# A change to a kernel

A Trainium2 kernel in raw Bass. Each change is traced through the code before it is run; then its result is given, and at the end why.

## The inputs

From the reference program:

~~~python
D_MODEL = 1024
BATCH = 1
SEQ = 256
DEPTH = 1
N_META = 16
BLOCK_Q = 128
EPS = 1e-6
MLA_HEADS = 8
MLA_Q_RANK = 256
MLA_KV_RANK = 256
MLA_NOPE_DIM = 64
MLA_ROPE_DIM = 32
MLA_V_DIM = 64
MLA_QK_DIM = MLA_NOPE_DIM + MLA_ROPE_DIM
ROPE_THETA = 10000.0
DIFF_HEADS = 4
DIFF_HEAD_DIM = 64
DIFF_V_DIM = 2 * DIFF_HEAD_DIM
DIFF_QK_WIDTH = DIFF_HEADS * 2 * DIFF_HEAD_DIM
DIFF_V_WIDTH = DIFF_HEADS * DIFF_V_DIM
NUM_BUCKETS = 32
MAX_DISTANCE = 128
_S1 = MLA_Q_RANK
_S2 = _S1 + MLA_KV_RANK
_S3 = _S2 + MLA_ROPE_DIM
_S4 = _S3 + DIFF_QK_WIDTH
_S5 = _S4 + DIFF_QK_WIDTH
IN_WIDTH = _S5 + DIFF_V_WIDTH
IN_SPLITS = (_S1, _S2, _S3, _S4, _S5)
MIX_WIDTH = MLA_HEADS * MLA_V_DIM + DIFF_V_WIDTH
PEER_HEADS = 8
PEER_N_KEYS = 128
PEER_N_EXPERTS = PEER_N_KEYS * PEER_N_KEYS
PEER_TOPK = 16
PEER_QUERY_DIM = 256
PEER_SUBKEY_DIM = PEER_QUERY_DIM // 2
PEER_CHUNK = 128
MEM_LEN = 256
HEAD_DIM = 64
CONV_CH = D_MODEL // 4
MOBA_WIDTH = D_MODEL // 2
GLA_WIDTH = D_MODEL // 4
def setup_inputs(seed=0):
    out = dict(first_inputs(seed))
    for name, value in second_inputs(seed + 1).items():
        if name != "x":
            out[name + "_2"] = value
    return out
def setup_inputs(seed=0):
    import zlib
    import numpy as np
    out = dict(_drawn_inputs(seed))
    spreads = {}
    factors = {'mla_q_norm': 5.27,
     'mla_kv_norm': 4.521,
     'mla_qk_norm_q': 5.222,
     'mla_qk_norm_k': 5.171,
     'sc_conv_b_2': 6.914,
     'gla_b_gate_2': 8.0,
     'gla_norm_g_2': 4.787,
     'norm_xattn_g_2': 8.0,
     'norm_mem_g_2': 8.0,
     'ffn_conv_b_2': 27.752,
     'norm_ffn_g_2': 8.0}
    for name, (base, spread) in spreads.items():
        noise = np.random.default_rng([zlib.crc32(name.encode()), seed]).standard_normal(out[name].shape)
        drawn = base * np.exp(spread * noise) if base else spread * noise
        out[name] = __import__('jax').numpy.asarray(drawn.astype(out[name].dtype))
    for name, factor in factors.items():
        out[name] = (out[name] * factor).astype(out[name].dtype)
    return out
~~~

## The kernel

This version passes the check below. Parts that the changes do not touch are left out, as marked.

~~~python
from contextlib import ExitStack
import math
import numpy as np
import concourse.bass as bass
from concourse import mybir
F32 = mybir.dt.float32
F32R = mybir.dt.float32r
BF16 = mybir.dt.bfloat16
U32 = mybir.dt.uint32
ALU = mybir.AluOpType
ACT = mybir.ActivationFunctionType
AX = mybir.AxisListType
P = 128
D = 1024
KT = D // P
NQ = 256
N_META = 16
NK = NQ + N_META
# ... lines 19 to 22 left out
QK, NOPE, ROPE, HEADS = 96, 64, 32, 8
DH = 4
# ... lines 25 to 27 left out
LINE = FAR + NQ + 1
# ... lines 29 to 32 left out
MH, GH, GDK, GDV, CHUNK = 8, 4, 32, 64, 64
NCH = NQ // CHUNK
# ... lines 35 to 38 left out
B_MEM = B_IN + 17
B_OUT = B_MEM + 4
# ... lines 41 to 46 left out
B_OUT2 = B_IN2 + 25
# ... lines 48 to 73 left out
class At:
    def __init__(self, first, i=0, stride=0):
        self.first, self.i, self.stride = first, i, stride
    def plus(self, k):
        return At(self.first + k, self.i, self.stride)
    def mod(self, m):
        assert self.stride % m == 0
        return self.first % m
    def div(self, m):
        assert self.stride % m == 0
        return self.value(self.first // m, self.stride // m)
    def value(self, first=None, stride=None):
        first = self.first if first is None else first
        stride = self.stride if stride is None else stride
        return first + self.i * stride if stride else first
def build(nc, dram):
    ctx = ExitStack()
    with ctx:
# ... lines 92 to 94 left out
        def sem(name):
            if name not in sems:
                sems[name] = ctx.enter_context(nc.semaphore(name))
            return sems[name]
# ... lines 99 to 102 left out
        res = sb("res", [P, KT, NQ])
        par = sb("par", [P, N_PARAMS])
        kept = sb("kept", [P, N_CONSTS_KEPT])
        ones = sb("ones", [P, P])
# ... lines 107 to 114 left out
        ps = ctx.enter_context(nc.psum_tensor("ps", [P, 8, 512], F32))
# ... lines 116 to 125 left out
        sq = area(KT * NK)
# ... lines 127 to 139 left out
        h_t = area(KT, NK)
# ... lines 141 to 164 left out
        map_of = area(2 * DH * 64)
# ... lines 166 to 169 left out
        rk = area(2, NK)
# ... lines 171 to 214 left out
        qd = area(NQ)
# ... lines 216 to 219 left out
        state = area(NCH, 256)
# ... lines 221 to 236 left out
        sub_r = rk[0:8, 0, 0:NQ]
# ... lines 238 to 261 left out
        scratch = nc.dram_tensor("bias_lines", (DH, P + 1, LINE), F32, kind="Internal").ap()
# ... lines 263 to 265 left out
        M_IN = 0
        M_OUT = M_IN + 17
        M_QUERY = M_OUT + KT
        M_PEER = M_QUERY + 2 * PH + EARLY
        M_IN2 = M_PEER
        M_OUT2 = M_IN2 + 25
        M_XQ = M_OUT2 + KT
        M_XO = M_XQ + 2
        M_FFN = M_XO + 2
        R_ATTN, R_MEM, R_PEER, R_MIX, R_XATTN, R_FFN, R_FINAL = range(7)
        DEFERRED = (R_MIX, R_XATTN, R_FFN)
# ... lines 277 to 282 left out
        for h in range(HEADS):
            units.append(dict(kind="mla", head=h, keys=NK, out=h))
        for h in range(DH):
            units.append(dict(kind="diff", head=h, map=0, keys=NK, out=None))
            units.append(dict(kind="diff", head=h, map=1, keys=NK, out=HEADS + h))
        for h in range(MH):
            units.append(dict(kind="moba", head=h, keys=NQ, out=HEADS + DH + h))
        for h in range(XH):
            units.append(dict(kind="xattn", head=h, keys=NQ, out=HEADS + DH + MH + h))
        U_MLA, U_DIFF, U_MOBA, U_X = (0, HEADS, HEADS + 2 * DH, HEADS + 2 * DH + MH)
# ... lines 293 to 311 left out
                    first = max(0, P * j - (units[u]["keys"] - NQ)) // 32 * 32
                yield j, min(P, units[u]["keys"] - P * j), first, at
                at += NQ - first
        def probs_width(u):
# ... lines 316 to 325 stand in the diff
        def rest_taken(n):
            owner = lo_owner(n.first)
            before = sum(lo_owner(k) == owner for k in range(n.first))
            per = sum(lo_owner(n.first + k) == owner for k in range(n.stride))
# ... lines 330 to 332 left out
        def _(sp):
# ... lines 334 to 338 left out
            def next_load(n):
                if B_MEM <= n.first - RING < B_OUT:
# ... lines 341 to 347 left out
                sp.wait_ge(sem("bank_free"), m.value())
# ... lines 349 to 398 left out
        def _(pool):
# ... lines 400 to 404 left out
            def los(a, b):
                for n in range(a, b):
                    if lo_owner(n) == "pool":
                        lo(At(n))
# ... lines 409 to 413 left out
            def add_squares(r, n):
                for k in range(1, KT - 1):
                    los(pool_at[0], n + k + 3)
                    pool_at[0] = max(pool_at[0], n + k + 3)
                    pool.wait_ge(sem("rms_squares"), KT * r + k + 1)
                    if squares_added[0]:
                        pool.wait_ge(sem("squares_added"), squares_added[0])
                    pool.tensor_tensor(sq[:, 0:NQ], sq[:, 0:NQ], sq[:, k * NQ:(k + 1) * NQ], ALU.add
# ... lines 422 to 434 left out
            pool.memset(ones[:, :], 1.0).then_inc(sem("ones_set"), 1)
# ... lines 436 to 441 left out
            pool.memset(map_of, 0.0)
            pool.memset(flat2(rk), 0.0)
# ... lines 444 to 446 left out
            los(B_IN, B_IN + 1)
            norm_lo(R_ATTN, NK)
            los(B_IN + 1, B_IN + 9)
# ... lines 450 to 452 left out
            pool.tensor_tensor(rope_a[:, :, 0:NQ], q_mla,
                               con("cos", QK, cst)[:, N_META:NK].unsqueeze(1).to_broadcast([QK, HEADS, NQ]),
                               ALU.mult).then_inc(sem("rope_cos"), 1)
            los(B_IN + 9, B_MEM)
            pool.wait_ge(sem("bias_loaded"), 16 * 2 * DH)
            pool.tensor_tensor(
                bias, bias, con("mask", at=cst).rearrange("p (t k) -> p t k", t=2).unsqueeze(1).to_broadcast([P, DH, 2, NK]),
                ALU.add).then_inc(sem("bias_ready"), 1)
            pool.wait_ge(sem("q_sum"), 1)
            pool.wait_ge(sem("k_sum"), 2)
            pool.memset(scores_sb[:, :, 0, P + N_META:2 * P], 0.0)
            normalise(U_MLA, U_MOBA)
            pool_at[0] = B_OUT
            add_squares(R_PEER, B_OUT)
            los(pool_at[0], B_QUERY + 2)
            norm_lo(R_PEER, NQ)
            los(B_QUERY + 2, B_QUERY + RING)
# ... lines 470 to 472 left out
            los(B_V, B_V + 2)
            def even(first, end):
# ... lines 475 to 479 left out
                los(first + RING * rounds, end)
            even(B_V + 2, B_IN2 + 2)
            even(B_IN2 + 2, B_OUT2 + 2)
            normalise(U_MOBA, U_X)
            pool_at[0] = B_OUT2 + 2
            add_squares(R_XATTN, B_OUT2)
            los(pool_at[0], B_XO)
            pool.wait_ge(sem("x_odd"), KT // 2 * operands(R_XATTN))
# ... lines 488 to 493 stand in the diff
            def hi(n):
                s = n.mod(RING)
                act.wait_ge(sem(f"raw_loaded{s}"), n.div(RING) * 16 + 16)
                if n.first >= RING:
# ... lines 498 to 505 left out
            def evacuate(n, m, dst, rows=P, T=NQ, scale=1.0):
                act.wait_ge(sem("block_used"), n + 1)
                act.activation(dst, ps[0:rows, m % 2, 0:T], ACT.Copy, scale=scale).then_inc(sem("bank_free"), 1)
            def squares(src, k, T, n=1):
                act.activation(sq[:, k * T:(k + n) * T], src, ACT.Square).then_inc(sem("rms_squares"), n)
            def sqrt_table():
                act.activation(eps[:, 5:6], eps[:, 4:5], ACT.Sqrt)
            def root(r, T, bank=2):
                act.wait_ge(sem("rms_sum"), r + 1)
                act.activation(rt[:, 0:T], ps[:, bank, 0:T], ACT.Sqrt, scale=1.0 / D, bias=E_MODEL).then_inc(sem("rms_root"), 1)
# ... lines 516 to 521 left out
            def gained_hi(r, gain, tiles):
                for k in tiles:
                    act.activation(x_k(0, k, NQ), res[:, k, :], ACT.Copy, scale=pcol(gain, k)).then_inc(sem("rms_hi"), 1)
            for c in range(4):
                at = slice(2 * c * NK, 2 * (c + 1) * NK)
                act.dma_start(flat2(h_t)[:, at], dram["h_t"][:, at]).then_inc(sem(f"h_loaded{c}"), 16)
# ... lines 528 to 532 left out
            for c in range(4):
                act.wait_ge(sem(f"h_loaded{c}"), 16)
                squares(flat2(h_t)[:, 2 * c * NK:2 * (c + 1) * NK], 2 * c, NK, 2)
# ... lines 536 to 549 left out
            def evacuate_in(j):
# ... lines 551 to 556 left out
                elif 5 <= j < 9:
                    act.activation(dq_sq[:, j - 5, :], b[:, N_META:NK], ACT.Square)
                    ins = act.activation(dqn[:, j - 5, :], b[:, N_META:NK], ACT.Copy, scale=pcol("dq"))
# ... lines 560 to 564 left out
                ins.then_inc(sem("bank_free"), 1)
            def lat_squares(w):
                src, n = ((proj[:, 0:2, N_META:NK], NQ), (proj[:, 2:4, :], NK))[w]
                act.wait_ge(sem("bank_free"), M_IN + 2 * w + 2)
                act.activation(lat_sq[:, w * 2 * NQ:w * 2 * NQ + 2 * n].rearrange("p (a b) -> p a b", a=2), src,
# ... lines 570 to 579 left out
            def k_out(w):
                act.wait_ge(sem("k_product"), w + 1)
                act.activation(sq[0:NOPE, 4 * w * NK:4 * (w + 1) * NK].rearrange("p (h n) -> p h n", h=4),
# ... lines 583 to 594 left out
            act.wait_ge(sem("rms_sum"), R_MEM + 1)
# ... lines 596 to 607 left out
            act.activation(xf[0:QK, 0:HEADS * NQ], banks(4, 4)[0:QK, :], ACT.Square).then_inc(sem("q_squares"), 1)
            evacuate_in(6)
            act.wait_ge(sem("line_stored"), 16 * DH)
            for h in range(DH):
                for t in range(2):
                    start = FAR - N_META - P * t
                    src = skewed[h, start:start + P * (LINE - 1)].rearrange("(p j) -> p j", j=LINE - 1)[:, 0:NK]
                    act.dma_start(bias[:, h, t, :], src).then_inc(sem("bias_loaded"), 16)
# ... lines 616 to 626 left out
            act.activation(rk[0:8, 0, :], ps[0:8, 3, 0:NK], ACT.Sqrt, scale=1.0 / QK, bias=E_MODEL[0:8]).then_inc(sem("k_root"), 1)
# ... lines 628 to 635 left out
            act.activation(rk[0:8, 1, :], ps[0:8, 3, 0:NK], ACT.Sqrt, scale=1.0 / 64, bias=E_MODEL[0:8]).then_inc(sem("k_root"), 1)
# ... lines 637 to 652 left out
            def soft(u):
                act.wait_ge(sem("max_ready"), u + 1)
                kind, h = units[u]["kind"], units[u]["head"]
                for t in range(2):
                    n = seen(u, t)
                    s = scores_sb[:, u % 3, t, 0:n]
                    src = ps[:, 2 + 2 * (u % 2) + t, 0:n] if kind == "xattn" else s
# ... lines 660 to 662 left out
            def probs_out(u):
# ... lines 664 to 666 left out
                act.activation(probs_t[:, o % 2, 0:n], ps[:, 6, 0:n], ACT.Copy).then_inc(sem("probs_ready"), 1)
            def head_out(u):
                kind, h, o = units[u]["kind"], units[u]["head"], units[u]["out"]
                act.wait_ge(sem("out_done"), o + 1)
                if kind == "diff":
                    act.activation(sq[:, h * NQ:(h + 1) * NQ], ps[:, out_bank(o), 0:NQ], ACT.Square).then_inc(sem("sub_squares"), 1)
                    dst, src = o_diff[:, h, :], ps[:, out_bank(o), 0:NQ]
                else:
                    rows = slice(64 * (h % 2), 64 * (h % 2) + 64)
                    dst, src = x_k(0, out_tile(kind, h), NQ)[rows], ps[rows, out_bank(o), 0:NQ]
                act.activation(dst, src, ACT.Copy).then_inc(sem("y_hi"), 1)
            def mix_hi():
                act.wait_ge(sem("block_used"), B_OUT2)
# ... lines 680 to 702 left out
            act.activation(sub_r, ps[0:8, 0, 0:NQ], ACT.Sqrt, scale=1.0 / (P * (1 - LAMBDA_INIT) ** 2),
                           bias=E_SUB[0:8]).then_inc(sem("sub_root"), 1)
            memory_out(3)
            for h in range(DH):
                act.wait_ge(sem("sub_ready"), h + 1)
                act.activation(x_k(0, 4 + h, NQ), xf[:, h * NQ:(h + 1) * NQ], ACT.Copy).then_inc(sem("sub_hi"), 1)
            his(B_OUT + 4)
            for j in range(KT):
                his(B_OUT + j + 4)
                act.wait_ge(sem("bank_free"), M_OUT + j + 1)
# ... lines 713 to 722 left out
                act.activation(a_out[:, c.mod(RING), :], ps[:, m.mod(2), 0:NQ], ACT.Gelu).then_inc(sem("bank_free"), 1)
# ... lines 724 to 809 left out
            act.wait_ge(sem("bank_free"), M_IN2 + 7)
            act.activation(flat2(silu_o), flat2(proj2[:, 22:24, :]), ACT.Silu).then_inc(sem("silu_ready"), 1)
            act.wait_ge(sem("gla_turned"), 1)
            act.activation(flat2(v_gla), banks(2, 2)[0:CHUNK, :], ACT.Copy).then_inc(sem("gla_v"), 1)
            act.activation(flat2(kend_t), ps[0:CHUNK, 4, :], ACT.Copy).then_inc(sem("gla_v"), 1)
# ... lines 815 to 828 left out
            for j in range(KT):
# ... lines 830 to 832 left out
                act.wait_ge(sem("bank_free"), M_OUT2 + j + 1)
# ... lines 834 to 843 left out
                act.wait_ge(sem("bank_free"), M_XO + b + 1)
# ... lines 845 to 852 left out
                    act.wait_ge(sem("bank_free"), p.value(M_FFN + 2 * p.first + half + 1, 2 * p.stride))
# ... lines 854 to 883 left out
        def _(dve):
# ... lines 885 to 895 left out
            def los(upto):
                while ahead[0] < min(upto, N_BLOCKS):
                    if lo_owner(ahead[0]) == "dve":
                        lo(At(ahead[0]))
                    ahead[0] += 1
# ... lines 901 to 925 left out
            dve.tensor_copy(rel_rep, rel_in.unsqueeze(2).to_broadcast([BUCKETS, DH, P])).then_inc(sem("rel_ready"), 1)
# ... lines 927 to 946 left out
            def latent_norm(w):
                src, dst, n, gain = ((proj[:, 0:2, N_META:NK], cqn, NQ, "qn"), (proj[:, 2:4, :], ckvn, NK, "kvn"))[w]
# ... lines 949 to 959 left out
            dve.wait_ge(sem("bank_free"), M_IN + 5)
# ... lines 961 to 971 left out
            dve.tensor_tensor(q_mla, q_mla, rope_a[:, :, 0:NQ], ALU.add).then_inc(sem("q_ready"), 1)
# ... lines 973 to 977 left out
            dve.tensor_tensor(rope_k, rope_k, rope_kc, ALU.add).then_inc(sem("rope_k_ready"), 1)
            los(B_IN + 14)
            dve.wait_ge(sem("k_root"), 1)
            dve.reciprocal(rk[0:8, 0, :], rk[0:8, 0, :]).then_inc(sem("k_inverse"), 1)
# ... lines 982 to 994 left out
            dve.reciprocal(rk[0:8, 1, :], rk[0:8, 1, :]).then_inc(sem("k_inverse"), 1)
# ... lines 996 to 1004 left out
            def soft_in(u):
# ... lines 1006 to 1008 left out
                src = [ps[:, b + t, 0:seen(u, t)] for t in range(2)]
# ... lines 1010 to 1015 left out
                if x["kind"] == "mla":
                    mask = con("mask", at=cst).rearrange("p (t k) -> p t k", t=2)
                    for t in range(2):
                        ins = dve.tensor_tensor_reduce(s[t], src[t], mask[:, t, 0:seen(u, t)], 1.0, -3.0e38, ALU.add, ALU.max, m[:, t:t + 1])
                    ins.then_inc(sem("scores_read"), 1)
                    dve.wait_ge(sem("scores_read"), u + 1)
# ... lines 1022 to 1024 left out
                if x["kind"] == "diff":
                    if u == U_DIFF:
                        dve.wait_ge(sem("bias_ready"), 1)
                    for t in range(2):
                        ins = dve.scalar_tensor_tensor(out=s[t], in0=src[t], scalar=rq[:, 1, t, 2 * h + x["map"]:2 * h + x["map"] + 1],
                                                       in1=bias[:, h, t, 0:seen(u, t)], op0=ALU.mult, op1=ALU.add)
                elif x["kind"] == "moba":
                    rel = con("rel", at=cst2).rearrange("p (t k) -> p t k", t=2)
                    for t in range(2):
                        ins = dve.scalar_tensor_tensor(out=s[t], in0=rel[:, t, 0:seen(u, t)], scalar=2.0 ** (-8.0 * (h + 1) / MH),
                                                       in1=src[t], op0=ALU.mult, op1=ALU.add)
                if x["kind"] == "xattn":
                    step(dve.tensor_reduce(m, ps[:, b:b + 2, 0:NQ], AX.X, ALU.max))
                else:
                    ins.then_inc(sem("scores_read"), 1)
                    dve.wait_ge(sem("scores_read"), u + 1)
# ... lines 1041 to 1052 left out
            def combine(u):
                dve.wait_ge(sem("row_inverse"), u + 1)
                dve.wait_ge(sem("probs_normed"), u)
                for t in range(2):
                    n = seen(u, t)
                    s = scores_sb[:, u % 3, t, 0:n]
                    ins = dve.scalar_tensor_tensor(out=s, in0=s, scalar=row_inv[:, u % 3, t:t + 1], in1=scores_sb[:, (u - 1) % 3, t, 0:n],
                                                   op0=ALU.mult, op1=ALU.add)
                ins.then_inc(sem("probs_normed"), 1)
            def finish(u):
# ... lines 1063 to 1065 left out
                rows = slice(64 * (x["head"] % 2), 64 * (x["head"] % 2) + 64)
                k = out_tile(x["kind"], x["head"])
                dve.wait_ge(sem("y_hi"), o + 1)
                dve.tensor_tensor(x_k(1, k, NQ)[rows], ps[rows, out_bank(o), 0:NQ], x_k(0, k, NQ)[rows].bitcast(F32),
                                  ALU.subtract).then_inc(sem("y_ready"), 1)
            def mix_lower():
                for w, (src, a) in enumerate(((conv_y, 0), (y_gla, 6))):
                    dve.wait_ge(sem("mix_hi"), w + 1)
                    dve.tensor_tensor(x_op[:, 1, a * NQ:(a + 2) * NQ], flat2(src), x_op[:, 0, a * NQ:(a + 2) * NQ].bitcast(F32),
                                      ALU.subtract).then_inc(sem("mix_lo"), 1)
            def attention(a, b, begun=0, inverted=0):
                before = None
                for s, p, o in walk(a, b):
# ... lines 1079 to 1087 left out
                    if s == OUT_LO_AT:
                        los(B_OUT + 1)
                    if s == U_MOBA + 2:
                        los(B_OUT2 + 2)
                    if s == U_MOBA + 4:
                        mix_lower()
                    if s == U_X + 2:
                        los(B_XO + 2)
                finish(before)
            soft_in(U_MLA)
            for t in range(3):
                rows = min(P, NK - P * t)
# ... lines 1100 to 1105 stand in the diff
                dve.wait_ge(sem("sub_hi"), h + 1)
                dve.tensor_tensor(x_k(1, 4 + h, NQ), xf[:, h * NQ:(h + 1) * NQ], x_k(0, 4 + h, NQ).bitcast(F32), ALU.subtract
                                  ).then_inc(sem("y_ready"), 1)
            dve.wait_ge(sem("y_hi"), HEADS + DH)
# ... lines 1110 to 1125 stand in the diff
                for half in range(2):
                    at = slice(8 * half, 8 * half + 8)
                    for t in range(2):
                        ins = dve.max(vals(t)[:, at], src(t) if half == 0 else rest_(t))
                    step(ins)
                    for t in range(2):
                        ins = dve.max_index(idx(t)[:, at].bitcast(U32), vals(t)[:, at], src(t) if half == 0 else rest_(t))
                    if half == 0:
                        for t in range(2):
                            ins = dve.match_replace(rest_(t), vals(t)[:, at], src(t), -3.0e38)
                        step(ins)
                return ins
            for j in range(2 * PH):
# ... lines 1139 to 1141 left out
                if j % 2:
                    h = j // 2
                    dve.wait_ge(sem("key_scores_read"), j + 1)
                    for t in range(2):
                        ins = dve.tensor_tensor(cand[:, t, :].rearrange("p (a b) -> p a b", a=TOPK),
                                                top_v[:, t, j - 1, :].unsqueeze(2).to_broadcast([P, TOPK, TOPK]),
                                                top_v[:, t, j, :].unsqueeze(1).to_broadcast([P, TOPK, TOPK]), ALU.add)
# ... lines 1149 to 1161 left out
            for half in range(2):
                for t in range(2):
# ... lines 1164 to 1167 left out
                    ins = dve.tensor_reduce(expert[:, half, t].rearrange("p a b -> p (a b)"), hits, AX.X, ALU.add)
                    step(ins)
            dve.wait_ge(sem("soft_exp"), 1)
            step(dve.tensor_reduce(soft_s.rearrange("p a b -> p (a b)"), soft_hk, AX.X, ALU.add))
# ... lines 1172 to 1230 left out
                dve.wait_ge(sem("bank_free"), M_PEER - RING + 1 + c)
# ... lines 1232 to 1251 left out
            def add_sum(r):
                for b in range(4):
# ... lines 1254 to 1257 left out
                    two = flat2(res[:, 2 * b:2 * b + 2, :])
                    dve.tensor_tensor(two, ps[:, 4 + b, :], two, ALU.add).then_inc(sem("res_ready"), 1)
                    if r == 0 and b:
                        gained_lo(R_MIX, "mix", range(2 * b - 2, 2 * b))
            los(B_IN2 + 2)
# ... lines 1263 to 1265 left out
            def evacuate_in2(j):
                while at_in2[0] <= j:
                    k = at_in2[0]
                    los(B_IN2 + k + 3)
# ... lines 1270 to 1273 left out
                                             ).then_inc(sem("bank_free"), 1)
# ... lines 1275 to 1281 left out
            for n in range(NCH):
                c = slice(CHUNK * n, CHUNK * n + CHUNK)
                ins = dve.tensor_tensor_scan(csum[:, c], ones[:, 0:CHUNK], log_a[:, c], 0.0, ALU.mult, ALU.add)
# ... lines 1285 to 1287 left out
            dve.wait_ge(sem("bank_free"), M_IN2 + 3)
            dve.scalar_tensor_tensor(out=qd, in0=proj2[:, 18, :], scalar=GDK ** -0.5, in1=e_pos, op0=ALU.mult, op1=ALU.mult)
# ... lines 1290 to 1292 left out
            step(dve.memset(state[:, 0, :], 0.0))
# ... lines 1294 to 1296 left out
            dve.tensor_tensor(a_gla.rearrange("p h n c -> p h (n c)").rearrange("p h (n c) -> p h n c", n=NCH),
                              ps[0:CHUNK, 4:8, 0:NQ].rearrange("p h (n c) -> p h n c", n=NCH),
                              con("gmask", CHUNK, cst2).unsqueeze(1).unsqueeze(1).to_broadcast([CHUNK, GH, NCH, CHUNK]),
                              ALU.mult).then_inc(sem("gla_a"), 1)
            for n in range(NCH - 1):
                dve.wait_ge(sem("gla_update"), n + 1)
                step(dve.tensor_tensor(upd[:, n, :], ps[:, 2 + n % 2, 0:256], con("gblk", at=cst2), ALU.mult))
                ins = dve.scalar_tensor_tensor(out=state[:, n + 1, :], in0=state[:, n, :], scalar=decay[:, n:n + 1],
                                               in1=upd[:, n, :], op0=ALU.mult, op1=ALU.add)
# ... lines 1306 to 1324 left out
            dve.wait_ge(sem("bank_free"), M_IN2 + 17)
            step(dve.tensor_tensor(flat2(conv_u), flat2(proj2[:, 2:4, :]), flat2(proj2[:, 4:6, :]), ALU.mult))
            for t in range(2):
                w = [pcol("scw", 3 * t + j) for j in range(3)]
                step(dve.tensor_scalar(conv_y[:, t, :], conv_u[:, t, :], w[2], pcol("scb", t), ALU.mult, ALU.add))
                for back in (1, 2):
                    step(dve.scalar_tensor_tensor(out=conv_y[:, t, back:NQ], in0=conv_u[:, t, 0:NQ - back], scalar=w[2 - back],
                                                  in1=conv_y[:, t, back:NQ], op0=ALU.mult, op1=ALU.add))
# ... lines 1333 to 1338 left out
            inverse(U_MOBA)
            evacuate_in2(23)
            inverse(U_MOBA + 1)
            evacuate_in2(24)
# ... lines 1343 to 1349 stand in the diff
            inverse_root(R_XATTN)
            for j in range(2):
                dve.wait_ge(sem("block_used"), B_XQ + j + 1)
                dve.scalar_tensor_tensor(out=q_x[:, j, :], in0=ps[:, (M_XQ + j) % 2, 0:NQ], scalar=0.125, in1=rb[:, 0:NQ],
                                         op0=ALU.mult, op1=ALU.mult).then_inc(sem("bank_free"), 1)
# ... lines 1355 to 1357 left out
            for b in range(2):
                dve.wait_ge(sem("block_used"), B_XO + b + 1)
                four = flat2(res[:, 4 * b:4 * b + 4, :])
                dve.tensor_tensor(four, banks(2 + 2 * b, 2), four, ALU.add).then_inc(sem("bank_free"), 1)
                los(B_FFN + 1)
                dve.wait_ge(sem("bank_free"), M_XO + b + 1)
                gained_lo(R_FFN, "ffn2", range(4 * b, 4 * b + 4))
            los(B_FFN + 2)
            inverse_root(R_FFN)
# ... lines 1367 to 1370 left out
                                  ).then_inc(sem("bank_free"), 1)
            def conv(p):
                for half, buf in enumerate((conv_a, conv_g)):
                    dve.wait_ge(sem("tap_done"), p.value(2 * p.first + half + 1, 2 * p.stride))
                    for back, done in ((1, "conv_step"), (2, "conv_done")):
                        a = PARAMS["cw"][0] + 3 * half + 2 - back
                        dve.scalar_tensor_tensor(out=buf[:, p.mod(2), back:NQ], in0=up_out[:, half, p.mod(2), 0:NQ - back],
                                                 scalar=par[:, bass.ds(p.value(a + 6 * p.first, 6 * p.stride), 1)],
                                                 in1=buf[:, p.mod(2), back:NQ], op0=ALU.mult, op1=ALU.add
# ... lines 1380 to 1406 left out
            los(B_FFN + 3)
# ... lines 1408 to 1416 left out
            norm(R_FINAL, res, "final", NQ, operand=False)
        @block.tensor
        def _(pe):
# ... lines 1420 to 1423 left out
            def project(n, m_bank, T=NQ, free=None, ready=None, tiles=range(KT), last=KT - 1):
                if 0 in tiles:
                    arrived(n)
                    if free is not None:
                        pe.wait_ge(*free)
                for k in tiles:
                    if ready is not None and ready(k) is not None:
                        pe.wait_ge(*ready(k))
                    for j, (w, x) in enumerate(parts(n.mod(RING), k * P, k * P + P, x_k(0, k, T), x_k(1, k, T))):
                        mm = pe.matmul(ps[:, m_bank, 0:T], w, x, start=(k == 0 and j == 0), stop=(k == last and j == 2))
                if last in tiles:
                    mm.then_inc(sem("block_used"), 1)
            def bank_free(m):
                return (sem("bank_free"), m - 1) if m >= 2 else None
            def projections(n, m, count, T=NQ, ready=None):
                for j in range(count):
                    project(At(n + j), (m + j) % 2, T, bank_free(m + j), ready if j == 0 else None)
            def norm_sum(r, k, T, bank=2):
                pe.wait_ge(sem("rms_squares"), KT * r + k + 1)
                mm = pe.matmul(ps[:, bank, 0:T], ones[:, :], sq[:, k * T:(k + 1) * T], start=(k == 0), stop=(k == KT - 1))
                if k == KT - 1:
                    mm.then_inc(sem("rms_sum"), 1)
# ... lines 1446 to 1448 left out
            def operand(r):
                return lambda k: (sem("x_odd" if k % 2 else "x_even"), KT // 2 * (operands(r) - 1) + k // 2 + 1)
            def mixed(n, m, r, begun):
                projections(n + begun, m + begun, KT - begun)
                pe.wait_ge(sem("squares_added"), KT - 2 if r == R_PEER else 2 * (KT - 2))
                pe.matmul(ps[:, 2, 0:NQ], ones[:, :], sq[:, 0:NQ], start=True, stop=False)
                pe.wait_ge(sem("rms_squares"), KT * (r + 1))
                pe.matmul(ps[:, 2, 0:NQ], ones[:, :], sq[:, (KT - 1) * NQ:KT * NQ], start=False, stop=True
                          ).then_inc(sem("rms_sum"), 1)
# ... lines 1458 to 1462 left out
            def keep_warm(n, bank):
                for _ in range(n):
                    pe.matmul(ps[:, bank, 0:P], ones[:, :], ones[:, :], start=True, stop=True)
# ... lines 1466 to 1520 left out
            pe.wait_ge(sem("line_ready"), DH)
# ... lines 1522 to 1533 left out
            spread(4, con("rot", QK, cst), flat2(q_mla), HEADS * NQ, QK).then_inc(sem("qk_turned"), 1)
# ... lines 1535 to 1568 left out
            pe.wait_ge(sem("bank_free"), M_IN + 13)
# ... lines 1570 to 1578 left out
            for h in range(DH):
                mm = pe.matmul(ps[:, 4 + h, 0:NK], map_of[:, P * h:P * h + P], rk[:, 1, :], start=True, stop=True)
# ... lines 1581 to 1583 left out
            pe.matmul(ps[:, 2, 0:2], ones[0:64, :], lam[0:64, 0:2], start=True, stop=True).then_inc(sem("lam_sum"), 1)
# ... lines 1585 to 1588 left out
            def memory(j, tiles=range(KT)):
                if j < 4:
                    n = B_MEM + j
                    if tiles[0] == 0:
# ... lines 1593 to 1596 left out
                    for k in tiles:
                        mm = pe.matmul(memory_at(j), raw[:, n % RING, k * P:k * P + P], mem_t[:, k, :],
                                       start=(k == 0), stop=(k == KT - 1), skip_group_check=True)
                    if tiles[-1] == KT - 1:
# ... lines 1601 to 1608 left out
            def scores(u):
                x = units[u]
                h, b = x["head"], 2 + 2 * (u % 2)
                if u >= 2:
                    pe.wait_ge(sem("exp_done" if units[u - 2]["kind"] == "xattn" else "scores_read"), u - 1)
                for t in range(2):
                    c, n = slice(P * t, P * t + P), seen(u, t)
                    half = slice(64 * (h % 2), 64 * (h % 2) + 64)
                    if x["kind"] == "mla":
                        q, k = q_full[:, h, c], k_full[:, h, 0:n]
                    elif x["kind"] == "diff":
                        half = slice(64 * x["map"], 64 * x["map"] + 64)
# ... lines 1621 to 1627 left out
            def outputs_out(o):
                pe.wait_ge(sem("y_hi"), o - 1)
                pe.wait_ge(sem("y_ready"), outputs_read(o))
            def turn(u):
# ... lines 1632 to 1635 left out
                if o:
                    pe.wait_ge(sem("probs_ready"), o)
# ... lines 1638 to 1643 left out
            def weigh(u):
# ... lines 1645 to 1648 left out
                pe.wait_ge(sem("probs_ready"), o + 1)
                if o >= 2:
                    outputs_out(o)
                rows = slice(0, P) if x["kind"] == "diff" else slice(64 * (h % 2), 64 * (h % 2) + 64)
# ... lines 1653 to 1663 left out
                mm.then_inc(sem("out_done"), 1)
            def sub_sum(h):
                pe.wait_ge(sem("sub_squares"), h + 1)
                mm = pe.matmul(ps[0:8, 0, 0:NQ], pair_in[:, 6 - 2 * h:14 - 2 * h], sq[:, h * NQ:(h + 1) * NQ],
# ... lines 1668 to 1673 stand in the diff
                        scores(s + 1)
                    if s is None and fill is not None:
                        fill(0 if p is not None else 1)
# ... lines 1677 to 1683 stand in the diff
                            sub_sum(units[o]["head"] - 1)
# ... lines 1685 to 1692 stand in the diff
                        turn(p)
                    if s in MEMORY_AT:
                        memory(MEMORY_AT.index(s))
            scores(U_MLA)
            pe.wait_ge(sem("bank_free"), M_OUT)
            pe.wait_ge(sem("k_ready"), 3)
            for t in range(3):
                rows = min(P, NK - P * t)
                if t == 2:
                    keep_warm(5, 0)
                    pe.wait_ge(sem("dv_ready"), 1)
                for h in range(DH):
                    mm = pe.transpose(ps[0:rows, 6 + t % 2, h * P:h * P + P], proj[:, 5 + h, P * t:P * t + rows], ident)
                mm.then_inc(sem("dv_turned"), 1)
            keep_warm(4, 0)
# ... lines 1708 to 1725 stand in the diff
                pe.wait_ge(sem("sub_keys_loaded"), 16)
                pe.wait_ge(sem("bank_free"), M_QUERY + 2 * j + 1)
                if j >= 2:
                    pe.wait_ge(sem("key_scores_read"), j - 1)
# ... lines 1730 to 1733 left out
            for j in range(2 * PH):
                for w in range(2 * j, 2 * j + 2):
                    projections(B_QUERY + w, M_QUERY + w, 1, NQ, operand(R_PEER) if w == 0 else None)
# ... lines 1737 to 1748 left out
            def beside(i, first=False):
                for j in range(RING):
# ... lines 1751 to 1759 left out
                    project(At(B_BESIDE + j, i, RING), m.mod(2), NQ, (sem("bank_free"), m.plus(-1).value()))
# ... lines 1761 to 1773 left out
            def expand_tokens(n, b, first=False):
                s = n.mod(RING)
                for t in range(2):
                    rows = slice(P * t, P * t + P)
# ... lines 1778 to 1793 left out
            def chunk(d, turn=False):
                n = At(B_PEER + 1 + 2 * d.first, d.i, 2 * d.stride)
                project(n, (d.first + 1) % 2, NQ, (sem("gelu_done"), d.value()) if d.first else None)
# ... lines 1797 to 1810 left out
            pe.wait_ge(sem("bank_free"), M_PEER)
            project(At(B_PEER), 0, NQ)
# ... lines 1813 to 1821 left out
            keep_warm(8, 3)
            def project_in2(j, count=1):
                projections(B_IN2 + j, M_IN2 + j, count, NQ, operand(R_MIX) if j == 0 else None)
# ... lines 1825 to 1827 left out
            pe.wait_ge(sem("bank_free"), M_IN2 + 1)
# ... lines 1829 to 1832 left out
            pe.wait_ge(sem("bank_free"), M_IN2 + 5)
            pe.wait_ge(sem("gla_end"), 1)
            for n in range(NCH):
                c = slice(CHUNK * n, CHUNK * n + CHUNK)
                for f in range(2):
                    pe.transpose(banks(2, 2)[0:CHUNK, n * 256 + f * P:n * 256 + f * P + P], proj2[:, 20 + f, c], ident)
                mm = pe.transpose(ps[0:CHUNK, 4, n * P:n * P + P], e_end[:, c], ident)
# ... lines 1840 to 1843 left out
            for h in range(GH):
                r = slice(GDK * h, GDK * h + GDK)
                for n in range(NCH):
                    c = slice(CHUNK * n, CHUNK * n + CHUNK)
                    mm = pe.matmul(ps[0:CHUNK, 4 + h, c], kd[r, c], qd[r, c], start=True, stop=True)
# ... lines 1849 to 1858 left out
            pe.wait_ge(sem("gla_a"), 1)
            pe.wait_ge(sem("gla_state"), NCH - 1)
            for f in range(2):
                if f:
# ... lines 1863 to 1870 stand in the diff
                                       a_gla[:, h, n, :], start=False, stop=True, skip_group_check=True)
            mm.then_inc(sem("gla_out"), 1)
            project(At(B_IN2 + 10), (M_IN2 + 10) % 2, NQ, None, None, range(KT // 2, KT))
            pe.wait_ge(sem("gla_squares"), 1)
            spread(4, con("blk64", at=cst2), sq, 2 * NQ).then_inc(sem("gla_sum"), 1)
            project_in2(11)
            pe.wait_ge(sem("bank_free"), M_IN2 + 11)
# ... lines 1878 to 1884 left out
            pe.wait_ge(sem("bank_free"), M_IN2 + 19)
# ... lines 1886 to 1889 left out
            pe.wait_ge(sem("bank_free"), M_OUT2)
            pe.wait_ge(sem("mv_ready"), 2)
            def first_out2(part):
                pe.wait_ge(sem("mix_lo"), part + 1)
                project(At(B_OUT2), M_OUT2 % 2, tiles=(range(0, 2), range(6, 8))[part], last=None)
            assert M_OUT2 % 2 == 0
            attention(U_MOBA, U_X, 2, first_out2)
            pe.wait_ge(sem("y_ready"), HEADS + DH + MH)
            project(At(B_OUT2), M_OUT2 % 2, tiles=range(2, 6), last=5)
            mixed(B_OUT2, M_OUT2, R_XATTN, 1)
            projections(B_XQ, M_XQ, 1, NQ, operand(R_XATTN))
            project(At(B_XQ + 1), (M_XQ + 1) % 2, NQ, bank_free(M_XQ + 1), None, range(KT // 2))
            pe.wait_ge(sem("bank_free"), M_XQ + 1)
# ... lines 1903 to 1905 left out
            project(At(B_XQ + 1), (M_XQ + 1) % 2, NQ, None, None, range(KT // 2, KT))
            pe.wait_ge(sem("bank_free"), M_XO)
            def cross_out(b, k, tiles=range(4)):
# ... lines 1909 to 1911 left out
                for f in tiles:
# ... lines 1913 to 1918 left out
            def first_heads(part):
                pe.wait_ge(sem("y_ready"), HEADS + DH + MH + 2)
                cross_out(0, 0, range(2 * part, 2 * part + 2))
            attention(U_X, U_END, 2, first_heads)
            cross_out(1, 0)
# ... lines 1924 to 1937 stand in the diff
                arrived(n)
                pe.wait_ge(sem("acts_ready"), p.value(NKEYS + p.first + 1))
                expand(n, p.mod(2), p.first == 0, last)
            def tile(p):
                n = At(B_FFN + 2 + 3 * p.first, p.i, 3 * p.stride)
# ... lines 1943 to 1951 left out
def constants():
# ... lines 1953 to 1956 left out
    put("blk64", np.kron(np.eye(2), np.ones((64, 64))))
    put("iota", np.tile(np.arange(P), (P, 1)))
    half = ROPE // 2
# ... lines 1960 to 1966 left out
    cos, sin = np.ones((QK, NK)), np.zeros((QK, NK))
# ... lines 1968 to 1974 left out
    d = N_META + P * t + p - np.arange(NK)[None, None, :]
# ... lines 1976 to 1984 left out
    put("gmask", (np.arange(CHUNK)[:, None] <= np.arange(CHUNK)[None, :]).astype(np.float32))
    put("gblk", (np.arange(P)[:, None] // GDK == np.arange(256)[None, :] // GDV).astype(np.float32))
    return c
def layout(a):
    def lay(name):
        return np.asarray(a[name], np.float32)
    def tiles(w):
# ... lines 1992 to 2004 left out
    up_a, up_g = (tiles(pad(up[:, FF * j:FF * (j + 1)], D, FT * P)) for j in range(2))
    down = pad(lay("ffn_w_down_2")[0], FT * P, D).reshape(FT, P, D)
    wo = lay("xattn_wo_2")[0].reshape(2, P, 2, 4, P).transpose(2, 1, 3, 0, 4).reshape(2, P, D)
    query = tiles(lay("peer_w_query")[0])
# ... lines 2009 to 2013 left out
    for group in (tiles(np.concatenate([w_in[:, :512], rope, w_in[:, 544:]], axis=1)), tiles(lay("xattn_wkv_2")[0]),
                  tiles(lay("w_out")[0]), early, peer, tiles(pad(lay("w_in_2")[0], D, 25 * P))[IN2_ORDER],
                  tiles(lay("w_out_2")[0]), tiles(lay("xattn_wq_2")[0]), wo, ffn):
# ... lines 2017 to 2041 left out
    for half in range(2):
# ... lines 2043 to 2070 left out
~~~

## The check

Each version is built for the chip and then run in the instruction-level simulator with its race detector on. The run must end, and the outputs must be finite and agree with the reference within bounds. A version can fail by a data race, a semaphore race, a deadlock, NaN or inf, wrong values, a read of memory that it has not written, or a refusal by the build. The simulator fills memory that was never written with NaN and refuses most reads of bytes that still belong to an earlier tile.

## Change 1, to the kernel above

~~~diff
--- before.py
+++ after.py
@@ -316,10 +316,16 @@
             return sum(NQ - first for _, _, first, _ in key_tiles(u))
         def memory_at(j):
             return ps[:, 0, NQ:2 * NQ] if j == 3 else ps[:, 0, 0:NQ]
+        def sub_rows(h):
+            return ps[:, 4 + h // 2, (h % 2) * NQ:(h % 2 + 1) * NQ]
         def out_bank(o):
             return 7 if o % 2 == 0 else 1
         def outputs_read(o):
             return min(o - 1, HEADS) if o <= HEADS + DH else o - 1
+        BEGUN_OUT = 3
+        BEGUN_BANK = (2, 3, 6)
+        def out_bank_of(k):
+            return BEGUN_BANK[k] if k < BEGUN_OUT else (M_OUT + k) % 2
         def walk(a, b):
             for i in range(a, b + 2):
                 yield (i if i < b else None, i - 1 if a <= i - 1 < b else None, i - 2 if i - 2 >= a else None)
@@ -488,6 +494,10 @@
             los(B_XO, B_FFN)
             normalise(U_X, U_END)
             los(B_FFN, B_FFN + 2)
+            for b in range(2):
+                pool.wait_ge(sem("rms_squares"), KT * R_FFN + 4 * b + 4)
+                pool.tensor_tensor(sq[:, 4 * b * NQ:(4 * b + 2) * NQ], sq[:, 4 * b * NQ:(4 * b + 2) * NQ],
+                                   sq[:, (4 * b + 2) * NQ:(4 * b + 4) * NQ], ALU.add).then_inc(sem("squares_folded"), 1)
             even(B_FFN + 2, N_BLOCKS)
         @block.scalar
         def _(act):
@@ -1100,6 +1110,7 @@
                 dve.wait_ge(sem("dv_turned"), t + 1)
                 dve.tensor_copy(v_diff[0:rows, t, :], ps[0:rows, 6 + t % 2, :]).then_inc(sem("dv_ready"), 1)
             attention(U_MLA, U_MOBA, 1)
+            los(B_OUT + 3)
             dve.wait_ge(sem("sub_root"), 1)
             dve.reciprocal(sub_r, sub_r).then_inc(sem("sub_inverse"), 1)
             def sub_lower(h):
@@ -1110,16 +1121,16 @@
             for h in range(DH):
                 dve.wait_ge(sem("sub_spread"), h + 1)
                 dve.scalar_tensor_tensor(out=xf[:, h * NQ:(h + 1) * NQ], in0=o_diff[:, h, :], scalar=pcol("subln"),
-                                         in1=ps[:, 2 + h, 0:NQ], op0=ALU.mult, op1=ALU.mult).then_inc(sem("sub_ready"), 1)
+                                         in1=sub_rows(h), op0=ALU.mult, op1=ALU.mult).then_inc(sem("sub_ready"), 1)
                 if h:
                     sub_lower(h - 1)
             sub_lower(DH - 1)
-            def add_residual(n, m, dst, src):
+            def add_residual(n, bank, dst, src):
                 dve.wait_ge(sem("block_used"), n + 1)
-                dve.tensor_tensor(dst, ps[:, m % 2, 0:NQ], src, ALU.add).then_inc(sem("bank_free"), 1)
+                dve.tensor_tensor(dst, ps[:, bank, 0:NQ], src, ALU.add).then_inc(sem("bank_free"), 1)
             for k in range(KT):
                 los(min(B_OUT + k + 3, B_QUERY))
-                add_residual(B_OUT + k, M_OUT + k, res[:, k, :], h_t[:, k, N_META:NK])
+                add_residual(B_OUT + k, out_bank_of(k), res[:, k, :], h_t[:, k, N_META:NK])
             dve.wait_ge(sem("bank_free"), M_QUERY)
             norm(R_PEER, res, "ffn", NQ)
             def top16(src, rest_, vals, idx):
@@ -1343,7 +1354,7 @@
             attention(U_MOBA, U_X, 2, 2)
             for k in range(KT):
                 los(B_OUT2 + k + 3)
-                add_residual(B_OUT2 + k, M_OUT2 + k, res[:, k, :], res[:, k, :])
+                add_residual(B_OUT2 + k, (M_OUT2 + k) % 2, res[:, k, :], res[:, k, :])
             dve.wait_ge(sem("bank_free"), M_XQ)
             gained_lo(R_XATTN, "xattn")
             los(B_XQ + 2)
@@ -1668,6 +1679,10 @@
                                start=False, stop=(h == DH - 1), skip_group_check=True)
                 if h == DH - 1:
                     mm.then_inc(sem("sub_sum"), 1)
+            def out_begun(j, tiles):
+                if j == 2 and tiles[0] == 0:
+                    pe.wait_ge(sem("probs_ready"), HEADS + DH)
+                project(At(B_OUT + j), out_bank_of(j), NQ, None, None, tiles)
             def attention(a, b, begun, fill=None):
                 for s, p, o in walk(a, b):
                     if s is not None and a + begun <= s + 1 < b:
@@ -1677,7 +1692,8 @@
                     if b == U_MOBA and o in LAST_MEMORY[0]:
                         memory(3, LAST_MEMORY[0][o])
                     if b == U_MOBA and o == b - 1:
-                        keep_warm(4, 2)
+                        out_begun(0, range(3, 4))
+                        out_begun(1, range(0, 2))
                     if o is not None:
                         weigh(o)
                         if units[o]["kind"] == "diff" and units[o]["out"] is not None and units[o]["head"]:
@@ -1685,8 +1701,9 @@
                     if b == U_MOBA and p in LAST_MEMORY[1]:
                         memory(3, LAST_MEMORY[1][p])
                     if b == U_MOBA and p == b - 1:
-                        pe.wait_ge(sem("scores_read"), b - 1)
-                        keep_warm(4, 2)
+                        pe.wait_ge(sem("scores_read"), b)
+                        pe.wait_ge(sem("y_ready"), HEADS)
+                        out_begun(0, range(0, 3))
                     if p in ENTRY_WARM:
                         keep_warm(ENTRY_WARM[p], 0)
                     if p is not None:
@@ -1708,18 +1725,20 @@
             pe.wait_ge(sem("dv_ready"), 3)
             attention(U_MLA, U_MOBA, 1)
             sub_sum(DH - 1)
-            keep_warm(8, 6)
+            out_begun(1, range(2, 4))
+            out_begun(2, range(0, 4))
+            keep_warm(2, 7)
             pe.wait_ge(sem("sub_inverse"), 1)
             for h in range(DH):
-                pe.matmul(ps[:, 2 + h, 0:NQ], map_of[:, P * h:P * h + P], rk[:, 0, 0:NQ], start=True, stop=True).then_inc(sem("sub_spread"), 1)
-            def heads_out(k):
-                return (sem("y_ready"), 2 * k + 2 if k < HEADS // 2 else HEADS // 2 + k + 1)
-            pe.wait_ge(sem("y_ready"), HEADS)
+                pe.matmul(sub_rows(h), map_of[:, P * h:P * h + P], rk[:, 0, 0:NQ], start=True, stop=True).then_inc(sem("sub_spread"), 1)
+            for j in range(BEGUN_OUT):
+                project(At(B_OUT + j), out_bank_of(j), NQ, None,
+                        (lambda k: (sem("y_ready"), HEADS // 2 + k + 1)) if j == 0 else None, range(KT // 2, KT))
             pe.wait_ge(sem("memory_out"), 4)
-            for half in (range(KT // 2), range(KT // 2, KT)):
-                for j in range(2):
-                    project(At(B_OUT + j), (M_OUT + j) % 2, NQ, (sem("bank_free"), M_OUT), heads_out if j == 0 else None, half)
-            mixed(B_OUT, M_OUT, R_PEER, 2)
+            pe.wait_ge(sem("sub_root"), 1)
+            for j in range(BEGUN_OUT, KT):
+                project(At(B_OUT + j), out_bank_of(j), NQ, (sem("bank_free"), M_OUT + j - 1))
+            mixed(B_OUT, M_OUT, R_PEER, KT)
             memory(4)
             keep_warm(14, 5)
             def key_scores(j):
@@ -1863,8 +1882,10 @@
                     project(At(B_IN2 + 10), (M_IN2 + 10) % 2, NQ, bank_free(M_IN2 + 10), None, range(KT // 2))
                 for n in range(NCH):
                     c = slice(CHUNK * n, CHUNK * n + CHUNK)
-                    pe.matmul(ps[:, 2 + f, c], state[:, n, P * f:P * f + P], qd[:, c], start=True, stop=False,
+                    pe.matmul(ps[:, 2 + f, c], state[:, n, P * f:P * f + P], qd[:, c], start=(n == 0), stop=False,
                               skip_group_check=True)
+                for n in range(NCH):
+                    c = slice(CHUNK * n, CHUNK * n + CHUNK)
                     for e in range(2):
                         h = 2 * f + e
                         mm = pe.matmul(ps[GDV * e:GDV * e + GDV, 2 + f, c], v_gla[:, n, GDV * h:GDV * h + GDV],
@@ -1924,14 +1945,16 @@
             pe.wait_ge(sem("y_ready"), HEADS + DH + MH + XH)
             for b in range(2):
                 cross_out(b, 1)
+            FOLDS = 0
             def up(p, n):
                 for half in range(2):
                     free = (sem("bank_free"), p.value(M_FFN + 2 * p.first - 1 + half, 2 * p.stride)) if p.first else None
                     if p.first == 0 and half == 0:
-                        for tiles in (range(KT // 2), range(KT // 2, KT)):
-                            project(n, 0, NQ, None, operand(R_FFN), tiles)
-                            for k in tiles:
-                                norm_sum(R_FFN, k, NQ)
+                        project(n, 0, NQ, None, operand(R_FFN))
+                        for k in (0, 1, 4, 5):
+                            pe.wait_ge(sem("squares_folded"), FOLDS + k // 4 + 1)
+                            mm = pe.matmul(ps[:, 2, 0:NQ], ones[:, :], sq[:, k * NQ:(k + 1) * NQ], start=(k == 0), stop=(k == 5))
+                        mm.then_inc(sem("rms_sum"), 1)
                     else:
                         project(n.plus(half), half, NQ, free)
             def down(p, n, last=False):
~~~

### Trace

1. The hunks, in order.
 - Helpers: `sub_rows(h)` gives banks 4, 4, 5, 5 in column halves. `out_bank_of(k)` gives banks 2, 3, 6 for k = 0..2, otherwise `(M_OUT + k) % 2`.
 - Pool: four sq tiles fold to two in each of two steps, with new semaphore `squares_folded`.
 - DVE: an added `los(B_OUT + 3)`, sub-norm input read through `sub_rows(h)`, and `add_residual` takes a bank (two callers).
 - PE: `out_begun` replaces some warm matmuls, spreads go to `sub_rows`, B_OUT blocks 0..2 finish early, blocks 3..7 follow, and `mixed` begins at KT.
 - PE GLA: `start=(n == 0)`, with the loop split in two.
 - PE FFN: `FOLDS`, and four sums in place of eight.

2. Fold on Pool. For b = 0 the wait is `KT * R_FFN + 4`, the count that the old `norm_sum` needed for k = 3. Tiles 0,1 gain 2,3. For b = 1, tiles 4,5 gain 6,7. PE reads k = 0,1 after `squares_folded` 1 and k = 4,5 after 2. Only Pool increments it. The start is at k = 0, the stop at k = 5, and the last matmul increments `rms_sum` once, as before. All eight tiles are counted. Could Pool stall? Its block B_FFN is already split, and the squares depend on cross-out work, not on a later Pool block. This closes.

3. GLA. Does dropping three starts per bank add onto old data? For f = 0 the n = 0 matmul covers 128 partitions of bank 2 and clears its written bits; n = 1..3 then find clear bits and overwrite their columns. The `a_gla` matmuls follow with `start=False` and add. The Trainium skill's PSUM page gives this as the first idiom: one clear per bank, with disjoint columns. f = 1 does the same in bank 3. Values hold.

4. Begun blocks: banks. U_MOBA is 16. At i = 16, p is 15, and PE waits `scores_read` 16. Unit 14 used banks 2,3 and unit 15 used 4,5, so all four have been read. `y_ready` 8 covers tiles 0..3, the eight MLA heads. Block 0 takes k = 0..2, then 3; block 1 takes k = 0,1, then 2,3; block 2 takes 0..3 in bank 6 after `probs_ready` 12, when all twelve probability copies have left bank 6. Then k = 4..7 continue with `start` false, since only k = 0 starts. Nothing else starts a group in banks 2, 3 or 6 in between. The warm matmuls in between, `keep_warm(2, 7)`, go to bank 7.

5. `keep_warm(2, 7)`: can ACT still be reading head 10 there? `sub_sum(3)` waits `sub_squares` 4. That Square is issued after head 10's Copy on ACT, which the skill calls a strict FIFO. Head 10 is a diff head, and DVE reads its result from `o_diff`. This closes on that order.

6. Does PE need operands that come only after it? `out_begun(1, range(0, 2))` calls `arrived(B_OUT + 1)` before `weigh(15)`. DVE's lower parts come from `los(B_OUT + 1)` in its attention and `los(B_OUT + 3)`, placed after its attention; Pool's come from `add_squares(R_PEER, B_OUT)`, whose first trip calls los up to B_OUT+4 before its wait. ACT's visible `his(B_OUT + 4)` stands after the `sub_ready` waits, and `sub_ready` depends on spreads issued after `out_begun(2)`. Whether ACT prepares B_OUT+1 and +2 earlier is in the omitted attention lines. A deadlock is possible but not shown.

7. Blocks 3..7. For j = 3 the bank is (17+3)%2 = 0 with `bank_free` M_OUT+2; `memory_out` 4 and `sub_root` 1 free both halves of bank 0. For j = 4 the bank is 1; its last user was head 11, whose result is already behind `y_ready` 12, waited in block 0 at k = 7. For j = 5, `bank_free` M_OUT+4 means residuals 0..3 have been read, which includes bank 0's block 3. For j = 7, M_OUT+6 covers block 5 in bank 0. `mixed` with KT projects nothing, and its sum in bank 2 follows `squares_added`, which depends on residual 0. The DVE call uses the same `out_bank_of`. Closed.

8. Sub-norm spread. PE issues:
`pe.matmul(sub_rows(h), ... start=True, stop=True).then_inc(sem("sub_spread"), 1)`
with no wait inside the loop. h = 0 writes bank 4 columns 0..255; h = 1 writes bank 4 columns 256..511; h = 2 and 3 do the same in bank 5. DVE does `dve.wait_ge(sem("sub_spread"), h + 1)` and reads `sub_rows(h)`. Are the bytes ordered? For each h, yes: the increment sits on the producing matmul. The second start clears only bits, so the data of h = 0 remains.

9. Is the bank itself ordered? At `sub_spread` = 1, DVE may read bank 4 on all 128 partitions. The next PE instruction is the h = 1 matmul into bank 4 on the same partitions, and it waits for nothing from DVE. The same holds for h = 2 and 3 in bank 5. The skill's PSUM page says a TensorE write and a VectorE read on one bank and quadrant at once raise a collision even at disjoint columns, and that guarding must be by bank. The matmul runs straight after its predecessor, just when DVE is released, so the overlap is natural.

10. Does some line close it? The removed form used `ps[:, 2 + h, 0:NQ]`, four separate banks, so the per-h increments were safe. The kernel elsewhere guards whole banks: `memory_out` 4 is awaited before block 3 writes bank 0 columns 0..255, though memory 3 lies in columns 256..511. The only wait before the spread loop is `sub_inverse`, which precedes every DVE read of these banks. No wait separates h = 1 from DVE's read of h = 0.

11. Weighing. The fold, the GLA group and the bank reuse for begun blocks close. The hi timing in step 6 is undecided by the printed lines. The unordered PE write and DVE read in banks 4 and 5 stand in plain code and arise on the ordinary schedule. The doubt is whether the detector counts disjoint columns of one bank. The forecast is a PSUM bank conflict.

Verdict before the run: it fails with a data race (chance of passing: 36 in 100).

### Result

The version failed with a data race.

~~~text
PsumBankConflict: PSUM bank conflict (core 0): DVE READ(ps) and the earlier PE WRITE(ps) both use PSUM bank 4, partitions 0-31, and nothing orders them: the earlier instruction is PE instruction #780 and engine DVE is only synchronized with PE instructions through #779.
Prior Instruction I-5171 :  PE Matmult out=[dt.float32@ps_set+2304:[[4096, 128], [1, 256]]] in=[dt.float32@big_set+29373:[[32768, 128], [1, 256]], dt.float32@big_set+28914:[[32768, 128], [1, 128]]] start_tensor_calc=True stop_tensor_calc=True tile_size=(128, 128) tile_position=(0, 0)  update:S[sub_spread]++1
Current Instruction I-2693 : DVE TensorScalarPtr wait:S[sub_spread]>=1 out=[dt.float32@big_set+2176:[[32768, 128], [1, 256]]] in=[dt.float32@big_set+14594:[[32768, 128], [1, 256]], dt.float32@par_set+20:[[255, 128], [1, 1]], dt.float32@ps_set+2048:[[4096, 128], [1, 256]]] op0=AluOpType.mult reverse0=False op1=AluOpType.mult reverse1=False apply_transpose=False is_tensor_scalar_addr=False is_scalar_tensor_tensor=True is_tensor_tensor_scan=False negate_second_output=False  update:S[sub_ready]++1
~~~

## Trying a fix

Steps 8 to 10 found this fault. DVE, released at `sub_spread` 1, reads bank 4 from `ps_set+2048`; the unordered PE instruction #780 writes `ps_set+2304` in that bank. DVE is synchronized only through #779, and bank 5 has the same pairing. DVE must wait for both writes of a pair.

~~~diff
--- before.py
+++ after.py
@@ -1120,5 +1120,5 @@
             dve.wait_ge(sem("y_hi"), HEADS + DH)
             for h in range(DH):
-                dve.wait_ge(sem("sub_spread"), h + 1)
+                dve.wait_ge(sem("sub_spread"), 2 * (h // 2) + 2)
                 dve.scalar_tensor_tensor(out=xf[:, h * NQ:(h + 1) * NQ], in0=o_diff[:, h, :], scalar=pcol("subln"),
                                          in1=sub_rows(h), op0=ALU.mult, op1=ALU.mult).then_inc(sem("sub_ready"), 1)
~~~

The waits become 2, 2, 4, 4, so both matmuls into bank 4 precede its reads, and likewise in bank 5. PE needs nothing from DVE between the four spreads, so no cycle arises. DVE reached this read, so PE had passed the begun blocks, which settles the doubt in step 6. The later folds and the GLA group close in the trace, but they come after the stop and could still hide a fault. Passing is likely. Chance of passing: 82 in 100.

The patched version passed the check.

The run confirms the cure: DVE reads banks 4 and 5 only after both matmuls into each, and the step 6 deadlock did not occur; the patched version was not run on a chip. It rules out only the overlap of DVE's h = 0 and h = 2 steps with the second matmul of their pair, which is the fault itself. Incrementing `sub_spread` by 1 after each pair, with DVE counting pairs, would also do. No run tested the fold or GLA hunk alone.

## Why change 1 failed

The deciding rule is the one on the Trainium skill's PSUM page: guard PSUM by bank and quadrant, not by address. Before the change, `ps[:, 2 + h, 0:NQ]` gave each spread a bank of its own, so the count `h + 1` covered every writer of the bank that DVE read.

A chip would be harmed by an overlap: the same page records `PSUM_COLLISION` and wrong data for colliding reads, disjoint columns included. On a chip: not run.

The trace in hindsight. Steps 8 to 10 decided it, and they hold: bytes ordered per h, bank not ordered, no closing wait.

Step 9 says the matmul runs "just when DVE is released"; that overlap is timing, which the message does not need.

Step 10's "every DVE read of these banks" holds only for the spreads, since DVE had read unit 15's scores in banks 4 and 5 earlier, in the reads that `scores_read` 16 counts; its conclusion is unaffected.

Step 6 rested on left-out ACT lines. The patched version passes with only the DVE wait changed, so that possible deadlock did not occur in the simulator, and the fold, GLA and begun blocks stand there too. Step 11's doubt, whether the detector counts disjoint columns, is settled by the message: it does.

To carry over. When a change packs several per-iteration matmul outputs into one PSUM bank, check that each reader is ordered against every writer of that bank in the same quadrants, not only the writer of its own columns: either the reader's wait count covers the write, or the write waits for the reader.
